# A change to a kernel

A Trainium2 kernel in raw Bass. Each change is traced through the code before it is run; then its result is given, and at the end why.

## The inputs

From the reference program:

~~~python
D_MODEL = 1024
BATCH = 1
SEQ = 128
DEPTH = 2
DEC_BATCH = 1
DEC_SEQ = 256
PAST_LEN = 128
GRID_W = 64
HEAD_DIM = 64
DIFF_HEADS = 4
GQA_HEADS = 8
GQA_KV_HEADS = 2
GQA_GROUP = GQA_HEADS // GQA_KV_HEADS
DIFF_WIDTH = DIFF_HEADS * 2 * HEAD_DIM
GQA_WIDTH = GQA_HEADS * HEAD_DIM
KV_WIDTH = GQA_KV_HEADS * HEAD_DIM
MIX_WIDTH = DIFF_WIDTH + GQA_WIDTH
IN_COLS = 3 * DIFF_WIDTH + GQA_WIDTH + 2 * KV_WIDTH
IN_SPLITS = (DIFF_WIDTH, 2 * DIFF_WIDTH, 3 * DIFF_WIDTH,
             3 * DIFF_WIDTH + GQA_WIDTH, 3 * DIFF_WIDTH + GQA_WIDTH + KV_WIDTH)
D_FF = 2816
N_EXPERTS = 8
TOP_K = 2
N_DENSE = (DEPTH + 1) // 2
N_MOE = DEPTH // 2
Q_BLOCK = 128
ROPE_THETA = 10000.0
EPS = 1e-6
DEEPNORM_ALPHA = (2 * DEPTH) ** 0.25
DEEPNORM_BETA = (8 * DEPTH) ** -0.25
kernel_name = "hybrid_diffusion_diffattn_gqa_moe_step"
~~~

The reference program's inputs, by name, type and shape:

~~~text
x_prompt: float32 [1, 128, 1024]
x_sample: float32 [1, 256, 1024]
cache_a_k: float32 [1, 2, 128, 4, 2, 64]
cache_a_v: float32 [1, 2, 128, 4, 128]
cache_b_k: float32 [1, 2, 128, 2, 64]
cache_b_v: float32 [1, 2, 128, 2, 64]
c: float32 [1, 1024]
c_ctx: float32 [1024]
w_ada: float32 [2, 1024, 6144]
b_ada: float32 [2, 6144]
w_in: float32 [2, 1024, 2304]
w_out: float32 [2, 1024, 1024]
diff_lambda: float32 [2, 4, 64]
diff_subln: float32 [2, 128]
qk_norm_gain: float32 [2, 2, 64]
ln_gain: float32 [2, 2, 1024]
ln_bias: float32 [2, 2, 1024]
w_ffn_gate: float32 [1, 1024, 2816]
w_ffn_up: float32 [1, 1024, 2816]
w_ffn_down: float32 [1, 2816, 1024]
w_router: float32 [1, 1024, 8]
w_moe_gate: float32 [1, 8, 1024, 2816]
w_moe_up: float32 [1, 8, 1024, 2816]
w_moe_down: float32 [1, 8, 2816, 1024]
~~~

## The kernel

This version passes the check below. Parts that the changes do not touch are left out, as marked.

~~~python
import math
from contextlib import ExitStack
import numpy as np
import concourse.bass as bass
from concourse import mybir
F32 = mybir.dt.float32
F32R = mybir.dt.float32r
I32 = mybir.dt.int32
ALU = mybir.AluOpType
ACT = mybir.ActivationFunctionType
AX = mybir.AxisListType.X
P = 128
D = 1024
KD = D // P
DEPTH = 2
NT = 3
HD = 64
DH, GH, GKV = 4, 8, 2
# ... lines 19 to 22 left out
AQ, AK, AV, BQ, BK, BV = 0, DW, 2 * DW, 3 * DW, 3 * DW + GW, 3 * DW + GW + KVW
F = 2816
FC = 256
NCH = F // FC
# ... lines 27 to 30 left out
SCALE = HD ** -0.5
TOKENS = NT * P
CT = 32
# ... lines 34 to 42 left out
C_ID, C_UP, C_ONES = 0, 128, 256
C_COS, C_SIN = 384, 512
C_SEL = 640
C_PIECE = 896
# ... lines 47 to 53 left out
C_END = C_LEVEL + 11
# ... lines 55 to 57 left out
RING = 11
# ... lines 59 to 126 left out
PROJ_HALVES = 14
WEIGHT_PARTS = PROJ_HALVES + 3 * NCH
ACT_PARTS = 8 + 6 + NT
def ada_expands_before(j):
    return [0, 1, 2, 3, 4, 6, 8, 9, 10, 11, 12, 12][j]
def build(nc, x_prompt, x_sample, cache_a_k, cache_a_v, cache_b_k, cache_b_v, c, c_ctx, w_ada,
# ... lines 133 to 136 left out
    with ctx:
# ... lines 138 to 147 left out
        cst = sb("cst", [P, C_END])
        x = sb("x", [P, NT, D])
        hT, hT_parts = sb_two("hT", [P, KD, TOKENS])
# ... lines 151 to 158 left out
        ada_row = sb("ada_row", [P, 512])
        gate2_rows = sb("gate2_rows", [P, 2, 512])
        mod = sb("mod", [P, 4, KD, 2])
        cond_raw = sb("cond_raw", [P, 2, KD])
        cond = small[:, 256:512].rearrange("p (k c) -> p k c", k=KD)
        bada = sb("bada", [P, 512])
# ... lines 165 to 210 left out
        proj_in_hi = scratch_parts[:, 5632:8704].rearrange("p (k t) -> p k t", k=KD)
# ... lines 212 to 221 left out
        ffn_in_hi = o_parts[:, :, :].rearrange("p i d -> p (i d)").rearrange("p (k t) -> p k t", k=KD)
# ... lines 223 to 230 left out
        mixed_end = hT[:, :, :].rearrange("p k t -> p (k t)")[:, 0:D]
# ... lines 232 to 243 left out
        ps = ctx.enter_context(nc.psum_tensor("ps", [P, 8, 512], F32))
# ... lines 245 to 247 left out
        bada_loaded = sem("bada_loaded")
# ... lines 249 to 257 left out
        ada_row_copied = sem("ada_row_copied")
        ada_expanded = sem("ada_expanded")
        ada_exp_copied = sem("ada_exp_copied")
        x_ready = sem("x_ready")
# ... lines 262 to 267 left out
        var_ready = sem("var_ready")
# ... lines 269 to 289 left out
        hidT_rest = sem("hidT_rest")
        weight_hi = sem("weight_hi")
        weight_lo = sem("weight_lo")
        input_hi = sem("input_hi")
        input_lo = sem("input_lo")
        proj_half_used = sem("proj_half_used")
        chunk_done = sem("chunk_done")
        tile_done = sem("tile_done")
        x_turned = sem("x_turned")
        modulated = sem("modulated")
# ... lines 300 to 338 left out
        def ada_piece(l, j):
            src = w_ada[l].rearrange("(p k) n -> p k n", k=KD)[:, :, 512 * j:512 * j + 512]
            gu_plan.append((("w", src, 512), (ada_mm, 12 * l + j + 1)))
        DENSE = NT * NCH
        for l in range(DEPTH):
            for j in range(4):
                ada_piece(l, j)
            for n, (c0, w) in enumerate(PIECE_COLS[m] for m in ORDER):
                src = w_in[l].rearrange("(k p) n -> p k n", p=P)[:, :, c0:c0 + w]
# ... lines 348 to 350 left out
            for n in range(2):
                src = w_out[l].rearrange("(k p) n -> p k n", p=P)[:, :, 512 * n:512 * n + 512]
                gu_plan.append((("w", src, 512), (out_mm, 6 * l + 6)))
            if l == 0:
                for ch in range(NCH):
# ... lines 356 to 363 left out
        first_gu = {0: 0, 1: 19 + NCH}
        dense_gu = 19
        def ln_rows(e):
            return {0: ln_par_first, 1: ln_par_dense, 3: ln_par_end}.get(e, [ln_par[:, 0, :], ln_par[:, 1, :]])
# ... lines 368 to 377 left out
        def proj_half(l, h):
            piece = h // 2 if h < 10 else 5 + (h - 10) // 2
            w = PIECE_COLS[ORDER[piece]][1] if piece < 5 else 512
            k = first_gu[l] + (4 + piece if piece < 5 else 17 + piece - 5)
            c0 = 4 * w * (h % 2)
            hi = out_w_hi if h == PROJ_HALVES - 1 else proj_w_hi[:, h % 3, 0:4 * w]
            return k, gu_ring[:, gu_slot[k], c0:c0 + 4 * w], gu_ring_parts[:, gu_slot[k], c0:c0 + 4 * w], hi
        def ffn_part(q):
            ch, part = divmod(q, 3)
            hi = ffn_w_hi[ch % 2][:, 2048 * part:2048 * part + 2048]
            if part == 2:
# ... lines 389 to 394 stand in the diff
            on = [eng.engine]
            name = f"experts_{eng.engine.name}"
# ... lines 397 to 401 left out
            with nc.body(f"{name}_top", valid_engines=on):
                t = nc.snap(count, min_val=0, max_val=NE - 1)
                variant = eng.value_load(sched[0:1, bass.ds(t, 1)], min_val=0, max_val=last)
                def hint(lo, hi):
                    if lo == hi:
                        ahead.append(eng.mark_branch_hint_location())
                        return
                    mid = (lo + hi) // 2
                    with eng.If(variant < mid + 1):
                        hint(lo, mid)
                    with eng.If(variant > mid):
                        hint(mid + 1, hi)
# ... lines 414 to 430 left out
        def _(sp):
            def load_chunk(slot, wg, wu, ch):
                for a, src in enumerate(gate_up_src(wg, wu, ch)):
                    sp.dma_start(chunk_view(slot)[:, :, a, :], src).then_inc(gu_landed[slot], 16)
            last_user = [None] * GU_SLOTS
            for k, ((kind, src, w), release) in enumerate(gu_plan):
# ... lines 437 to 440 left out
                if kind == "w":
                    for a in range(2):
                        sp.dma_start(piece_view(k, w)[:, 4 * a:4 * a + 4, :],
                                     src[:, 4 * a:4 * a + 4, :]).then_inc(gu_landed[slot], 16)
                else:
                    load_chunk(slot, w_ffn_gate[0], w_ffn_up[0], src)
                    for ch in ([] if src == 0 else [src - 1] if src < NCH - 1 else [src - 1, src]):
                        if ch == 0:
                            sp.wait_ge(out_mm, 6)
                        if ch >= D_SLOTS:
                            sp.wait_ge(chunk_done, ch - D_SLOTS + 1)
                        sp.dma_start(down_view(ch % D_SLOTS), down_src(w_ffn_down[0], ch)).then_inc(
                            d_landed[ch % D_SLOTS], 16)
            def load_granule(t, pos):
                kind, sc, q, _ = granule_of(pos)
                dst, landed = ring[pos % RING], ring_landed[pos % RING]
# ... lines 457 to 462 left out
                else:
                    for f in range(2):
                        r0 = FS * sc + FC * q + P * f
                        sp.dma_start(dst[:, D * f:D * f + D], w_moe_down[0, t][r0:r0 + P, :]).then_inc(landed, 16)
# ... lines 467 to 489 left out
            for i in range(NT):
                sp.wait_ge(out_ready[i], 1)
                dst = y_prompt[0] if i == 0 else y_sample[0][P * (i - 1):P * i, :]
                sp.dma_start(dst, x[:, i, :]).then_inc(y_stored, 16)
            sp.wait_ge(y_stored, 16 * NT)
        @block.gpsimd
        def _(pool):
            n_rstd = [0]
            def rstds(n, width):
                for _ in range(n):
                    n_rstd[0] += 1
                    pool.wait_ge(var_ready, n_rstd[0])
                    pool.tensor_tensor(rstd[:, 0:width], var_in[:, 0:width], neg_half[:, 0:width],
                                       ALU.pow).then_inc(rstd_ready, 1)
            def load_params(l):
                src = [(lam_in[:, :, :], diff_lambda[l].rearrange("a d -> (a d)").partition_broadcast(P)
# ... lines 506 to 513 left out
                for dst, s in src:
                    pool.dma_start(dst, s).then_inc(params_loaded, 16)
            def load_ln(l, which):
                dst = ln_rows(2 * l + which)
                pool.dma_start(dst[0], ln_gain[l, which].partition_broadcast(P)).then_inc(ln_loaded, 16)
                pool.dma_start(dst[1], ln_bias[l, which].partition_broadcast(P)).then_inc(ln_loaded, 16)
            pool.memset(cond[:, :, :], 0.0).then_inc(pads_cleared, 1)
            pool.memset(bada[:, :], 0.0).then_inc(pads_cleared, 1)
# ... lines 522 to 524 left out
            pool.dma_start(bada[0:12, :], b_ada[0].rearrange("(j n) -> j n", n=512)).then_inc(bada_loaded, 16)
            pool.dma_start(cst[:, :], consts).then_inc(first_loaded, 16)
# ... lines 527 to 529 left out
            for l in range(DEPTH):
# ... lines 531 to 544 left out
                pool.wait_ge(x_ready, 6 * l + 3)
                if l == 0:
                    pool.wait_ge(ada_mm, 12)
                    pool.dma_start(bada[0:12, :], b_ada[1].rearrange("(j n) -> j n", n=512)).then_inc(bada_loaded, 16)
                    pool.wait_ge(ada_expanded, 16)
# ... lines 550 to 559 left out
            for i in range(NT):
                n_rstd[0] += 1
                pool.wait_ge(var_ready, n_rstd[0])
# ... lines 563 to 572 left out
        def _(act):
            def copy_ada_row(l, j):
                a = 12 * l + j
                act.wait_ge(ada_mm, a + 1)
                if j >= 10:
                    dst = gate2_rows[:, j - 10, :]
                    if l:
                        act.wait_ge(ada_expanded, 16)
                else:
# ... lines 582 to 588 stand in the diff
                if h == PROJ_HALVES - 1:
                    act.wait_ge(s_mm, UNITS * (l + 1))
                elif h >= 3:
# ... lines 592 to 595 left out
                elif l:
                    act.wait_ge(out_mm, 6 * l)
                act.activation(hi, value, ACT.Copy).then_inc(weight_hi, 1)
            def split_ffn_weight(q):
                ch, part = divmod(q, 3)
                value, _, hi = ffn_part(q)
                if part < 2:
# ... lines 603 to 606 left out
                else:
                    act.wait_ge(d_landed[ch % D_SLOTS], 16 * (ch // D_SLOTS + 1))
# ... lines 609 to 627 stand in the diff
                        if hi is not None:
                            act.wait_ge(hT_dve, 4 * h + kc // 2 + 1)
                            act.activation(hi[:, kc, :], hT[:, kc, :], ACT.Copy).then_inc(input_hi, 1)
                        continue
                    act.wait_ge(xT_mm, 8 * h + kc + 1)
                    act.wait_ge(ada_exp_copied, 16 * l + (12 if which else 4))
                    b = 4 + kc % 2
                    act.activation(hT[:, kc, 0:P], ps[:, b, 0:P], ACT.Identity,
                                   bias=mod[:, 2 * which, kc, 0:1], scale=mod[:, 2 * which + 1, kc, 0:1])
                    act.activation(hT[:, kc, P:TOKENS], ps[:, b, P:TOKENS], ACT.Identity,
                                   bias=mod[:, 2 * which, kc, 1:2],
                                   scale=mod[:, 2 * which + 1, kc, 1:2]).then_inc(hT_act, 1)
                    if hi is not None:
                        act.wait_ge(hT_act, 4 * h + kc // 2 + 1)
                        act.activation(hi[:, kc, :], hT[:, kc, :], ACT.Copy).then_inc(input_hi, 1)
            def copy_qkv(l, place):
                n = ORDER[place]
                c0, w = PIECE_COLS[n]
                for i in range(NT):
                    q = 15 * l + 3 * place + i
                    act.wait_ge(qkv_mm, q + 1)
                    dst, src = qkv[:, i, c0:c0 + w], ps[:, (3 * place + i) % 4, 0:w]
                    if n == 3:
                        dst = dst.rearrange("p (h g d) -> p g h d", g=GKV, d=HD)
                        src = src.rearrange("p (g h d) -> p g h d", g=GKV, d=HD)
                    act.activation(dst, src, ACT.Copy).then_inc(qkv_copied, 1)
            def copy_qt(l, gs):
                for g in gs:
# ... lines 656 to 658 left out
                    dst = {0: qT[:, 0:4, t0:t0 + P], 1: kT[:, 0:4, t0:t0 + P], 3: qT[:, 4:8, t0:t0 + P],
                           4: kT[:, 4:5, t0:t0 + P], "ca": kT[:, 0:4, TOKENS:TOKENS + P],
                           "cb": kT[:, 4:5, TOKENS:TOKENS + P]}[n]
                    m = dst.shape[1]
                    act.activation(dst, ps[:, 4 + g % 4, 0:P * m].rearrange("p (h t) -> p h t", h=m),
                                   ACT.Copy).then_inc(qt_copied, 1)
            def exps(l, v):
# ... lines 666 to 671 left out
                for cc in range(2):
                    ins = act.activation(prob[:, v % 2, cc, 0:nk], ps[:, 2 * (v % 2) + cc, 0:nk], ACT.Exp,
                                         bias=nbias[:, v % 2, cc:cc + 1], scale=SCALE,
                                         accum_out=rsum[:, v % 4, cc:cc + 1])
                ins.then_inc(exp_done, 1)
            def copy_pT(l, v):
# ... lines 678 to 684 left out
                act.activation(pT[:, v % 2, cc, 0:nk], ps[:, 4 + cc, 0:nk], ACT.Copy).then_inc(pT_act, 1)
            def copy_second_gate(l):
                for k in range(12, 16):
                    act.wait_ge(ada_expanded, 16 * l + k + 1)
                    if k == 12:
                        act.wait_ge(var_ready, 15 * l + 12)
                    k4 = k % 4
                    act.activation(gate[:, k4 % 2, 512 * (k4 // 2):512 * (k4 // 2) + 512],
                                   ps[:, 6 + k % 2 if l else k4, :], ACT.Copy).then_inc(ada_exp_copied, 1)
            def copy_hiddenT(s, k, w):
                act.wait_ge(hidT_mm, s + 1)
                dst = (hidT_hi if w == FC else hidT)[:, k % 2, :, :].rearrange("p f t -> p (f t)")[:, 0:w]
                act.activation(dst, ps[:, 6 + k % 2, 0:w], ACT.Copy).then_inc(hidT_copied, 1)
            def silu(s, k, w):
                act.wait_ge(gu_mm, s + 1)
                act.activation(sil[:, k % 2, 0:w], ps[:, 6 + k % 2, 0:w], ACT.Silu).then_inc(sil_ready, 1)
            act.wait_ge(cond_loaded, 32)
# ... lines 702 to 717 stand in the diff
                act.activation(lam_exp[:, :], lam_sum[:, :], ACT.Exp).then_inc(lam_exps, 1)
                if l:
# ... lines 720 to 727 left out
                for v in range(UNITS + 1):
                    if v < UNITS:
                        exps(l, v)
                    if v < 6 and v % 3 == 2:
                        copy_ada_row(l, 4 + v // 3)
                    if v >= 9 and v % 3 == 0:
                        copy_ada_row(l, 3 + v // 3)
# ... lines 735 to 738 left out
                for i in range(NT):
                    for hf in range(2):
                        act.wait_ge(oT_mm, 6 * l + 2 * i + hf + 1)
                        act.activation(proj_in_hi[:, 4 * hf:4 * hf + 4, P * i:P * i + P],
                                       ps[:, 2 * i + hf, :].rearrange("p (k t) -> p k t", k=4),
                                       ACT.Copy).then_inc(input_hi, 1)
                if l == 0:
# ... lines 746 to 753 stand in the diff
                else:
                    silu(0, 0, FC)
                    split_ffn_weight(2)
# ... lines 757 to 767 stand in the diff
                act.activation(h_hi[:, k // 2, 512 * (k % 2):512 * (k % 2) + 512], ps[:, 1 + k, :],
                               ACT.Copy).then_inc(hTok_hi, 1)
# ... lines 770 to 772 left out
            def diag_of(i):
                if i:
                    act.wait_ge(rows_mm, i)
                for q in range(4):
                    ins = act.activation(diag[:, q, :], ident, ACT.Identity, scale=where[:, i, q:q + 1])
                ins.then_inc(diag_ready, 1)
            def first_columns(slots):
                act.activation(hT[:, :, 0:P], hT_all[:, :, slots], ACT.Copy).then_inc(hTg_act, 1)
# ... lines 781 to 783 left out
            for m in range(0, 16, 2):
# ... lines 785 to 790 left out
                act.activation(hT_all[:, m % KD, HALF_SLOTS * (m // KD):HALF_SLOTS * (m // KD) + HALF_SLOTS], ps[:, GATHER_BANKS[m % 4], 0:HALF_SLOTS],
                               ACT.Copy).then_inc(gather_act, 1)
                if m == 2:
                    diag_of(2)
                if m == 4:
                    act.wait_ge(rows_mm, NT)
                    for q in range(4):
                        act.activation(where_rows[q], ps[:, ROW_BANKS[q], 0:TOKENS], ACT.Copy).then_inc(rows_copied, 1)
# ... lines 799 to 805 left out
            def expert(t, ng, tail):
# ... lines 807 to 810 left out
                if w > P:
                    base0 = act.value_load(sched[0:1, bass.ds(t + NE, 1)], min_val=0, max_val=SLOTS_PADDED - w)
                    act.wait_ge(gu_mm, s0)
                    act.activation(hT[:, 0:4, P:w], hT_all[:, 0:4, bass.ds(base0 + P, w - P)], ACT.Copy).then_inc(
# ... lines 815 to 823 left out
                def copy_turned(k):
# ... lines 825 to 827 left out
                    act.activation(hidT_e[:, k % 2, 0:n], ps[:, 6 + k % 2, 0:n], ACT.Copy).then_inc(
# ... lines 829 to 836 left out
                for n, b in enumerate(order):
                    count = 1 if n < blocks - 1 else 4 - blocks
                    if b < ng:
                        act.wait_ge(y_mm, t * 3 + (n + 1))
                        act.activation(y_sb[:, b, 0:512], ps[:, 2 * b, :], ACT.Copy).then_inc(y_act, count)
                    elif tail == 2:
                        act.wait_ge(pick_gT_ready, t * 3 + 3)
                        act.wait_ge(y_mm, t * 3 + (n + 1))
                        act.activation(y_sb[0:64, b, 0:512], ps[0:64, 2 * b, :], ACT.Copy).then_inc(y_act, count)
                    else:
                        act.wait_ge(pick_gT_ready, t * 3 + 3)
                        act.wait_ge(y_mm, t * 3 + (n + 1))
                        for c in range(2):
                            ins = act.activation(y_sb[32 * c:32 * c + 32, b, 256 * c:256 * c + 256],
                                                 ps[32 * c:32 * c + 32, 2 * b, 0:256], ACT.Copy)
                        ins.then_inc(y_act, count)
            expert_loop(act, lambda t, variant: None, expert)
            for i in range(NT):
                act.wait_ge(shift_ready, i + 1)
                act.activation(x[:, i, :], x[:, i, :], ACT.Identity, bias=shift[:, i:i + 1],
                               scale=rstd[:, i:i + 1]).then_inc(normed, 1)
        @block.vector
        def _(dve):
# ... lines 860 to 865 left out
            def rstd_of(width, mean_scale, src, meanwhile=lambda: None):
                dve.tensor_scalar(var_in[:, 0:width], src, mean_scale, EPS, ALU.mult, ALU.add).then_inc(var_ready, 1)
                n_rstd[0] += 1
                meanwhile()
                dve.wait_ge(rstd_ready, n_rstd[0])
            def copy_expansion(l, k):
                dve.wait_ge(ada_expanded, 16 * l + k + 1)
                if k < 4 or 8 <= k < 12:
                    j = k if k < 4 else k - 2
                    s = j // 2 if j < 4 else j // 2 - 1
                    dst = mod[:, s, 4 * (j % 2):4 * (j % 2) + 4, :]
                    ins = dve.tensor_scalar(dst, ps[:, 7, 0:8].rearrange("p (k a) -> p k a", a=2),
# ... lines 878 to 881 left out
                ins.then_inc(ada_exp_copied, 1)
            n_weight, n_input = [0], [0]
            def weight_rest(value, lo, hi):
                n_weight[0] += 1
                dve.wait_ge(weight_hi, n_weight[0])
                dve.tensor_tensor(lo, value, hi.bitcast(F32), ALU.subtract).then_inc(weight_lo, 1)
            def input_rest(dst, value, hi):
# ... lines 889 to 899 stand in the diff
                    dve.wait_ge(xT_mm, 8 * h + kc + 1)
                    b = 4 + kc % 2
                    dve.tensor_scalar(hT[:, kc, 0:P], ps[:, b, 0:P], mod[:, 2 * which + 1, kc, 0:1],
                                      mod[:, 2 * which, kc, 0:1], ALU.mult, ALU.add)
                    dve.tensor_scalar(hT[:, kc, P:TOKENS], ps[:, b, P:TOKENS], mod[:, 2 * which + 1, kc, 1:2],
                                      mod[:, 2 * which, kc, 1:2], ALU.mult, ALU.add).then_inc(hT_dve, 1)
                    if hi is not None:
                        for q in ([0] if kc == 1 else [kc - 2, kc - 1]):
                            input_rest(hT_parts[:, q, :], hT[:, q, :], hi[:, q, :])
                if hi is not None:
                    input_rest(hT_parts[:, KD - 1, :], hT[:, KD - 1, :], hi[:, KD - 1, :])
            def rope(i, c0, heads):
# ... lines 912 to 916 left out
                cos = cst[:, C_COS + HD * (i - 1):C_COS + HD * i].unsqueeze(1).broadcast_to([P, heads, HD])
                sin = cst[:, C_SIN + HD * (i - 1):C_SIN + HD * i].rearrange("p (a s d) -> p a s d", a=2, s=2)
# ... lines 919 to 1002 left out
            def norm_part(l, v):
# ... lines 1004 to 1011 left out
                elif step == 1:
                    link(dve.tensor_reduce(var_in[:, 0:DH], sq, AX, ALU.add))
                    dve.tensor_scalar(var_in[:, 0:DH], var_in[:, 0:DH], 1.0 / (2 * HD), EPS, ALU.mult,
                                      ALU.add).then_inc(var_ready, 1)
                elif step == 2:
# ... lines 1017 to 1020 left out
                else:
                    lam_init = 0.8 - 0.6 * math.exp(-0.3 * l)
# ... lines 1023 to 1038 stand in the diff
                    link(dve.scalar_tensor_tensor(out=x_rows, in0=x_rows, scalar=ALPHA, in1=product,
                                                  op0=ALU.mult, op1=ALU.add))
                    for a in range(2):
                        ins = dve.bn_stats(stats[:, a, :], x[:, i, 512 * a:512 * a + 512])
                    link(ins)
                    link(dve.bn_aggr(mv[:, :], stats[:, :, :]))
                    rstd_of(1, 1.0, mv[:, 1:2], lambda: meanwhile(i))
                    link(dve.tensor_scalar(x[:, i, :], x[:, i, :], mv[:, 0:1], rstd[:, 0:1],
                                           ALU.subtract, ALU.mult))
                    link(dve.tensor_tensor(x[:, i, :], x[:, i, :], gain, ALU.mult))
# ... lines 1049 to 1054 stand in the diff
                                  ALU.mult).then_inc(hid_ready, 1)
            link(dve.memset(neg_half[:, :], -0.5))
            link(dve.memset(var_in[:, :], 1.0))
            dve.wait_ge(first_loaded, 48)
            for l in range(DEPTH):
                if l == 0:
# ... lines 1061 to 1068 stand in the diff
                weight_rest(*proj_half(l, 4)[1:])
                for i in range(NT):
                    post(l, 3, i)
# ... lines 1072 to 1097 left out
                for i in range(NT):
                    for hf in range(2):
                        part = (slice(None), slice(4 * hf, 4 * hf + 4), slice(P * i, P * i + P))
                        input_rest(hT_parts[part], ps[:, 2 * i + hf, :].rearrange("p (k t) -> p k t", k=4),
                                   proj_in_hi[part])
                if l == 0:
                    weight_rest(*ffn_part(0))
# ... lines 1105 to 1112 stand in the diff
                    ffn_mul(0, 0, FC)
                    weight_rest(*ffn_part(2))
                    for s in range(1, DENSE + 1):
                        if s:
                            dve.wait_ge(hidT_copied, s)
                            b = (s - 1) % 2
                            dve.tensor_tensor(hidT_lo[:, b, :, :],
# ... lines 1120 to 1132 stand in the diff
            dve.tensor_tensor(expo[:, :, :], logit[:, :, :], top[:, :].unsqueeze(2).broadcast_to([P, NT, NE]),
                              ALU.subtract).then_inc(top_ready, 1)
            pr3 = pair[:, :].rearrange("p (i e f) -> p i e f", i=NT, e=NE)
# ... lines 1136 to 1142 left out
            low = cst[:, C_LOW:C_LOW + 64]
# ... lines 1144 to 1267 left out
            def expert(t, ng, tail):
# ... lines 1269 to 1274 left out
                if w > P:
                    dve.wait_ge(gu_mm, s0)
                    dve.tensor_copy(hT[:, 4:8, P:w], hT_all[:, 4:8, bass.ds(base0 + P, w - P)]).then_inc(hTg_rest_dve, 1)
# ... lines 1278 to 1323 left out
            def variance(i):
# ... lines 1325 to 1329 left out
                dve.tensor_scalar(var_in[:, i:i + 1], mv_end[:, i, 1:2], 1.0, EPS, ALU.mult, ALU.add).then_inc(var_ready, 1)
# ... lines 1331 to 1353 left out
        def _(pe):
            def ada_rows(l, j, k, chunks=range(KD)):
# ... lines 1356 to 1378 stand in the diff
                    if k < 8:
                        pe.wait_ge(ada_row_copied, 12 * l + 4 + half + 1)
                        row = ada_row[:, :]
                    else:
                        pe.wait_ge(ada_row_copied, 12 * l + 12)
                        row = gate2_rows[:, half, :]
                    if k < 12 or l:
                        pe.wait_ge(ada_exp_copied, 16 * l + (k if k < 13 else k - 1))
# ... lines 1387 to 1399 stand in the diff
                for kc in range(KD):
                    if kc >= 2:
                        pe.wait_ge(hT_dve if kc % 2 else hT_act, 4 * h + kc // 2)
                    for i in range(NT):
                        ins = pe.transpose(ps[:, 4 + kc % 2, P * i:P * i + P], x[:, i, P * kc:P * kc + P], ident)
                    ins.then_inc(xT_mm, 1)
                    if routed and kc >= 2:
                        logits(kc - 2)
                pe.wait_ge(hT_act, 4 * h + 4)
                if routed:
                    logits(KD - 2)
                pe.wait_ge(hT_dve, 4 * h + 4)
                if routed:
                    logits(KD - 1).then_inc(logit_mm, 1)
            def logits(kc):
                for i in range(NT):
                    ins = pe.matmul(ps[:, i, 0:NE], hT[:, kc, P * i:P * i + P], w_rt[:, kc, :],
# ... lines 1417 to 1424 left out
            def project_half(l, h, banks, before, done):
                _, _, lo, hi = proj_half(l, h)
                w = lo.shape[1] // 4
                lo = lo.rearrange("p (k n) -> p k n", k=4)
                hi = hi.rearrange("p (k n) -> p k n", k=4)
                pe.wait_ge(weight_lo, WEIGHT_PARTS * l + h + 1)
                for i in range(NT):
                    before(i)
                    for q in range(4):
                        kc = 4 * (h % 2) + q
                        t = slice(P * i, P * i + P)
                        ins = split_products(ps[:, banks[i], 0:w], proj_in_hi[:, kc, t], hT_parts[:, kc, t], hi[:, q, :],
# ... lines 1437 to 1439 left out
                    elif i == NT - 1:
                        ins.then_inc(proj_half_used, 1)
            def project(l, n):
                def bank_free(i):
# ... lines 1444 to 1449 stand in the diff
            def turn_qk(l, gs):
                for g in gs:
# ... lines 1452 to 1454 left out
                    elif n in (0, 1):
# ... lines 1456 to 1458 left out
                    for m in range(1 if n in (4, "cb") else 4):
                        src = {0: qkv[:, i, AQ + P * m:AQ + P * m + P], 1: qkv[:, i, AK + P * m:AK + P * m + P],
# ... lines 1461 to 1463 left out
                        ins = pe.transpose(ps[:, 4 + g % 4, P * m:P * m + P], src, ident)
                    ins.then_inc(qt_mm, 1)
            def scores(l, v):
                u = UNITS * l + v
                i, pr = tile_of_unit(v)
                k0, nk = (0, P) if i == 0 else (P, 3 * P)
                if v >= 2:
                    pe.wait_ge(exp_done, u - 1)
                for cc in range(2):
                    ins = pe.matmul(ps[:, 2 * (v % 2) + cc, 0:nk], qT[HD * cc:HD * cc + HD, pr, P * i:P * i + P],
                                    kT[HD * cc:HD * cc + HD, min(pr, 4), k0:k0 + nk], start=True, stop=True)
# ... lines 1475 to 1508 left out
            def gate_up(s, half):
                ch, i = divmod(s, NT)
                _, lo, hi = ffn_part(3 * ch + half)
                lo = lo.rearrange("p (k n) -> p k n", k=4)
                hi = hi.rearrange("p (k n) -> p k n", k=4)
                t = slice(P * i, P * i + P)
                for q in range(4):
                    kc = 4 * half + q
                    ins = split_products(ps[:, 6 + s % 2, :], ffn_in_hi[:, kc, t], hT_parts[:, kc, t], hi[:, q, :],
# ... lines 1518 to 1525 left out
            def down(s):
                ch, i = divmod(s, NT)
                lo, hi = [w.rearrange("p (f n) -> p f n", f=2) for w in ffn_part(3 * ch + 2)[1:]]
                pe.wait_ge(hidT_rest, s + 1)
                for n in range(2):
                    c = slice(512 * n, 512 * n + 512)
                    for f in range(2):
                        ins = split_products(ps[:, 2 * i + n, :], hidT_hi[:, s % 2, f, :], hidT_lo[:, s % 2, f, :],
                                             hi[:, f, c], lo[:, f, c], ch == 0 and f == 0, ch == NCH - 1 and f == 1)
                return ins
            pe.wait_ge(silu_done, 1)
# ... lines 1537 to 1548 stand in the diff
                    turn_qk(l, gs)
                pe.wait_ge(qkv_copied, 15 * l + 15)
                pe.wait_ge(qt_copied, NGROUPS * (l + 1))
                scores(l, 0)
                for v in range(UNITS + 2):
# ... lines 1554 to 1556 left out
                    if q < 2 and r == 1:
                        ada_rows(l, 4 + q, k0 + 9 + q)
                    if 2 <= q < 8 and r:
                        ada_rows(l, 4 + q, k0 + 9 + q, range(4 * (r - 1), 4 * r))
# ... lines 1561 to 1564 left out
                    if q < 2 and r == 2:
                        ada_expand(l, EXPAND_OF[4 + q][0])
                    if q and r == 0:
                        for k in EXPAND_OF[3 + q][-1:]:
                            ada_expand(l, k)
                pe.wait_ge(o_copied, UNITS * (l + 1))
                for i in range(NT):
                    for hf in range(2):
                        for m in range(4):
# ... lines 1574 to 1580 stand in the diff
                    for n in range(2):
                        for kc in range(KD):
                            _, _, lo, hi = proj_half(l, 10 + 2 * n + kc // 4)
                            c = slice(512 * (kc % 4), 512 * (kc % 4) + 512)
                            ins = split_products(ps[:, 2 * i + n, :], proj_in_hi[:, kc, t], hT_parts[:, kc, t], hi[:, c],
# ... lines 1586 to 1592 stand in the diff
                    pe.wait_ge(router_loaded, 16)
                    turn_x(l, 1)
                    pe.wait_ge(ada_exp_copied, 32)
                if l == 0:
                    for s in range(DENSE + 1):
                        ch, i = divmod(s, NT)
                        if s < DENSE:
                            if i == 0:
                                pe.wait_ge(weight_lo, PROJ_HALVES + 3 * ch + 2)
                            if s >= 2:
                                pe.wait_ge(hidT_rest, s - 1)
                            if s < NT:
                                pe.wait_ge(input_lo, 14 + s + 1)
                            gate_up(s, 0)
                        if s == 0:
                            pe.wait_ge(modulated, 2)
                            for k in range(12, 16):
                                ada_expand(l, k)
# ... lines 1611 to 1619 stand in the diff
                            pe.wait_ge(modulated, 3)
                        if s:
# ... lines 1622 to 1624 left out
                            ins = down(s - 1)
                            if pi == NT - 1:
# ... lines 1627 to 1632 stand in the diff
                    ins = pe.transpose(ps[:, 1 + k, P * m:P * m + P], hT[:, 4 * hf + m, P * i:P * i + P], ident)
                ins.then_inc(hTok_mm, 1)
            def rows_of(i):
                pe.wait_ge(diag_ready, i + 1)
                for q in range(4):
                    ins = pe.matmul(ps[:, ROW_BANKS[q], P * i:P * i + P], cst[:, C_ONES:C_ONES + P], diag[:, q, :],
# ... lines 1639 to 1643 left out
            for i in range(NT):
                for b in range(i):
                    pe.matmul(ps[:, 0, 32 + NE * i:32 + NE * i + NE], cst[:, C_ONES:C_ONES + P], chosen[:, b, :],
                              start=(b == 0), stop=False)
                pe.matmul(ps[:, 0, 32 + NE * i:32 + NE * i + NE], cst[:, C_UP:C_UP + P], chosen[:, i, :],
                          start=(i == 0), stop=True)
            for i in range(NT):
                ins = pe.matmul(ps[:, 0, 64:64 + NE], cst[:, C_ONES:C_ONES + P], chosen[:, i, :],
# ... lines 1652 to 1657 left out
            for hf in range(2):
                pe.wait_ge(pick_ready, hf + 1)
                for kc in range(KD):
# ... lines 1661 to 1663 left out
                    for n, i in enumerate((2, 0, 1)):
                        for part in (h_hi, h_lo):
                            if m == 0 and part is h_lo:
                                pe.wait_ge(hTok_lo, (3, 5, 6)[n])
                            ins = pe.matmul(ps[:, GATHER_BANKS[m % 4], 0:HALF_SLOTS], part[:, i, P * kc:P * kc + P],
# ... lines 1669 to 1829 left out
~~~

## The check

Each version is built for the chip and then run in the instruction-level simulator with its race detector on. The run must end, and the outputs must be finite and agree with the reference within bounds. A version can fail by a data race, a semaphore race, a deadlock, NaN or inf, wrong values, a read of memory that it has not written, or a refusal by the build. The simulator fills memory that was never written with NaN and refuses most reads of bytes that still belong to an earlier tile.

## Change 1, to the kernel above

~~~diff
--- before.py
+++ after.py
@@ -389,6 +389,8 @@
                 return d_ring[:, ch % D_SLOTS, :], d_ring_parts[:, ch % D_SLOTS, :], hi
             k, c = gu_slot[dense_gu + ch], slice(2048 * part, 2048 * part + 2048)
             return gu_ring[:, k, c], gu_ring_parts[:, k, c], hi
+        def piece_bank(l, j):
+            return [0, 1, 7, 6][j] if l and j < 4 else 7
         def parts_at(s):
             return [3] if s == 1 else [4, 5] if s == 2 else [s + 3] if s + 3 < DENSE else []
         def expert_loop(eng, at_top, run):
@@ -582,7 +584,7 @@
                     dst = ada_row[:, :]
                     if a:
                         act.wait_ge(ada_expanded, 16 * l + ada_expands_before(j))
-                act.activation(dst, ps[:, 7, :], ACT.Copy).then_inc(ada_row_copied, 1)
+                act.activation(dst, ps[:, piece_bank(l, j), :], ACT.Copy).then_inc(ada_row_copied, 1)
             def split_proj_weight(l, h):
                 k, value, _, hi = proj_half(l, h)
                 act.wait_ge(gu_landed[gu_slot[k]], gu_value[k])
@@ -609,19 +611,25 @@
                     if ch >= 2:
                         act.wait_ge(chunk_done, ch - 1)
                 act.activation(hi, value, ACT.Copy).then_inc(weight_hi, 1)
-            def modulate_tile(i):
+            def copy_columns(j):
+                act.wait_ge(ada_expanded, 16 + j + 1)
+                act.activation(mod[:, j // 2, 4 * (j % 2):4 * (j % 2) + 4, :],
+                               ps[:, piece_bank(1, j), 0:8].rearrange("p (k a) -> p k a", a=2), ACT.Identity,
+                               bias=cst[:, C_ONES:C_ONES + 1] if j >= 2 else 0.0).then_inc(ada_exp_copied, 1)
+            def modulate_tile(l, i):
                 cd = min(i, 1)
-                act.wait_ge(x_turned, i + 1)
-                act.wait_ge(ada_exp_copied, 12)
+                s, hi = (0, proj_in_hi) if l else (1, ffn_in_hi)
+                act.wait_ge(x_turned, NT * l + i + 1)
+                act.wait_ge(ada_exp_copied, 20 if l else 12)
                 for kc in range(KD):
                     src = ps[:, 2 * i + kc // 4, P * (kc % 4):P * (kc % 4) + P]
-                    ins = act.activation(hT[:, kc, P * i:P * i + P], src, ACT.Identity, bias=mod[:, 2, kc, cd:cd + 1],
-                                         scale=mod[:, 3, kc, cd:cd + 1])
+                    ins = act.activation(hT[:, kc, P * i:P * i + P], src, ACT.Identity, bias=mod[:, 2 * s, kc, cd:cd + 1],
+                                         scale=mod[:, 2 * s + 1, kc, cd:cd + 1])
                 ins.then_inc(modulated, 1)
-                act.wait_ge(modulated, i + 1)
-                act.activation(ffn_in_hi[:, :, P * i:P * i + P], hT[:, :, P * i:P * i + P], ACT.Copy).then_inc(input_hi, 1)
+                act.wait_ge(modulated, NT * l + i + 1)
+                act.activation(hi[:, :, P * i:P * i + P], hT[:, :, P * i:P * i + P], ACT.Copy).then_inc(input_hi, 1)
             def modulate(l, which):
-                h = l + which
+                h = l
                 hi = None if which else proj_in_hi
                 for kc in range(KD):
                     if kc % 2:
@@ -702,16 +710,16 @@
             act.wait_ge(pads_cleared, 2)
             act.activation(cond[:, :, 0:2], cond_raw[:, :, :].rearrange("p a k -> p k a"), ACT.Silu).then_inc(silu_done, 1)
             for l in range(DEPTH):
-                for j in range(4):
-                    copy_ada_row(l, j)
-                    if l:
-                        act.wait_ge(ada_expanded, 16 + j + 1)
-                        act.activation(mod[:, j // 2, 4 * (j % 2):4 * (j % 2) + 4, :],
-                                       ps[:, 7, 0:8].rearrange("p (k a) -> p k a", a=2), ACT.Identity,
-                                       bias=cst[:, C_ONES:C_ONES + 1] if j >= 2 else 0.0).then_inc(ada_exp_copied, 1)
+                if l == 0:
+                    for j in range(4):
+                        copy_ada_row(l, j)
                 split_proj_weight(l, 0)
                 split_proj_weight(l, 1)
-                modulate(l, 0)
+                if l == 0:
+                    modulate(l, 0)
+                else:
+                    for i in range(NT):
+                        modulate_tile(1, i)
                 split_proj_weight(l, 2)
                 act.wait_ge(params_loaded, 112 * (l + 1))
                 act.wait_ge(lam_sums, l + 1)
@@ -746,8 +754,8 @@
                     act.wait_ge(stored, 64)
                     split_ffn_weight(0)
                     split_ffn_weight(1)
-                    modulate_tile(0)
-                    modulate_tile(1)
+                    modulate_tile(0, 0)
+                    modulate_tile(0, 1)
                 copy_second_gate(l)
                 if l:
                     modulate(l, 1)
@@ -757,11 +765,17 @@
                     for s in range(1, DENSE + 1):
                         copy_hiddenT(s - 1, s - 1, FC)
                         if s == 1:
-                            modulate_tile(2)
+                            modulate_tile(0, 2)
                         for q in parts_at(s):
                             split_ffn_weight(q)
                         if s < DENSE:
                             silu(s, s, FC)
+                        if s == DENSE - 1:
+                            copy_ada_row(1, 0)
+                    for j in range(4):
+                        copy_columns(j)
+                        if j < 3:
+                            copy_ada_row(1, j + 1)
             act.wait_ge(stored, 128)
             for n, k in enumerate(HALF_ORDER):
                 act.wait_ge(hTok_mm, n + 1)
@@ -889,11 +903,11 @@
                 n_input[0] += 1
                 dve.wait_ge(input_hi, n_input[0])
                 dve.tensor_tensor(dst, value, hi.bitcast(F32), ALU.subtract).then_inc(input_lo, 1)
-            def tile_rest(i):
+            def tile_rest(l, i):
                 part = (slice(None), slice(None), slice(P * i, P * i + P))
-                input_rest(hT_parts[part], hT[part], ffn_in_hi[part])
+                input_rest(hT_parts[part], hT[part], (proj_in_hi if l else ffn_in_hi)[part])
             def modulate(l, which):
-                h = l + which
+                h = l
                 hi = None if which else proj_in_hi
                 dve.wait_ge(ada_exp_copied, 16 * l + (12 if which else 4))
                 for kc in range(1, KD, 2):
@@ -1023,16 +1037,17 @@
                     link(dve.scalar_tensor_tensor(out=v3, in0=v3, scalar=1.0 - lam_init,
                                                   in1=subln[:, :].unsqueeze(1).broadcast_to([P, DH, 2 * HD]),
                                                   op0=ALU.mult, op1=ALU.mult))
-            def residual(l, which, source, waits, between=lambda i: None, meanwhile=lambda i: None):
+            def residual(l, which, source, waits, between=lambda i: None, meanwhile=lambda i: None,
+                         tiles=range(NT)):
                 e = 2 * l + which
                 gain, bias = ln_rows(e)
                 dve.wait_ge(ln_loaded, 32 * (e + 1))
                 if which:
                     dve.wait_ge(ada_exp_copied, 16 * (l + 1))
-                for i in range(NT):
+                for i in tiles:
                     waits(i)
                     cd = 0 if i == 0 else 1
-                    product = {0: source(i), 3: mixed_end.rearrange("p (a n) -> p a n", a=2)}.get(
+                    product = {0: source(i), 1: source(i), 3: mixed_end.rearrange("p (a n) -> p a n", a=2)}.get(
                         e, mixed.rearrange("p (a n) -> p a n", a=2))
                     x_rows = x[:, i, :].rearrange("p (a n) -> p a n", a=2)
                     link(dve.tensor_tensor(product, source(i), gate[:, cd, :].rearrange("p (a n) -> p a n", a=2), ALU.mult))
@@ -1049,6 +1064,10 @@
                     dve.tensor_tensor(x[:, i, :], x[:, i, :], bias, ALU.add).then_inc(x_ready, 1)
                     dve.wait_ge(x_ready, 3 * e + i + 1)
                     between(i)
+            def dense_norm(tiles):
+                residual(0, 1, lambda i: ps[:, 2 * i:2 * i + 2, :],
+                         lambda i: dve.wait_ge(tile_done, i + 1) if i < NT - 1 else dve.wait_ge(chunk_done, NCH),
+                         tiles=tiles)
             def ffn_mul(s, k, w):
                 dve.wait_ge(sil_ready, s + 1)
                 dve.tensor_tensor(hid[:, k % 2, 0:w], sil[:, k % 2, 0:w], ps[:, 6 + k % 2, w:2 * w],
@@ -1061,8 +1080,14 @@
                     for k in range(4):
                         copy_expansion(l, k)
                 weight_rest(*proj_half(l, 0)[1:])
+                if l:
+                    tile_rest(1, 0)
                 weight_rest(*proj_half(l, 1)[1:])
-                modulate(l, 0)
+                if l == 0:
+                    modulate(l, 0)
+                else:
+                    tile_rest(1, 1)
+                    tile_rest(1, 2)
                 weight_rest(*proj_half(l, 2)[1:])
                 lam(l)
                 weight_rest(*proj_half(l, 3)[1:])
@@ -1105,8 +1130,8 @@
                     weight_rest(*ffn_part(1))
                 residual(l, 0, lambda i: ps[:, 2 * i:2 * i + 2, :],
                          lambda i: dve.wait_ge(out_mm, 6 * l + 2 * i + 2),
-                         lambda i: tile_rest(0) if l == 0 and i == 1 else None,
-                         lambda i: tile_rest(1) if l == 0 and i == 2 else None)
+                         lambda i: tile_rest(0, 0) if l == 0 and i == 1 else None,
+                         lambda i: tile_rest(0, 1) if l == 0 and i == 2 else None)
                 if l:
                     modulate(l, 1)
                 else:
@@ -1120,13 +1145,14 @@
                                               ps[:, 6 + b, 0:FC].rearrange("p (f t) -> p f t", f=2),
                                               hidT_hi[:, b, :, :].bitcast(F32), ALU.subtract).then_inc(hidT_rest, 1)
                         if s == 1:
-                            tile_rest(2)
+                            tile_rest(0, 2)
                         for q in parts_at(s):
                             weight_rest(*ffn_part(q))
+                        if s == DENSE - 1:
+                            dense_norm([0])
                         if s < DENSE:
                             ffn_mul(s, s, FC)
-                    residual(l, 1, lambda i: ps[:, 2 * i:2 * i + 2, :],
-                             lambda i: dve.wait_ge(tile_done, i + 1) if i < NT - 1 else dve.wait_ge(chunk_done, NCH))
+                    dense_norm([1, 2])
             dve.wait_ge(logit_mm, 1)
             link(dve.tensor_copy(logit[:, :, :], ps[:, 0:NT, 0:NE]))
             link(dve.tensor_reduce(top[:, :], logit[:, :, :], AX, ALU.max))
@@ -1356,23 +1382,27 @@
                 a = 12 * l + j
                 if chunks[0] == 0:
                     pe.wait_ge(gu_landed[gu_slot[k]], gu_value[k])
-                    if a:
+                    if l and j < 2:
+                        pe.wait_ge(var_ready, 13)
+                    elif l and j < 4:
+                        pe.wait_ge(hidT_rest, DENSE)
+                    elif a:
                         pe.wait_ge(ada_row_copied, a)
                         pe.wait_ge(ada_exp_copied, 16 * l + ada_expands_before(j))
                 w = piece_view(k)
                 for kc in chunks:
                     g = CT * (kc % 4)
-                    pe.matmul(ps[g:g + CT, 7, :], cond[:, kc, :], w[:, kc, :], start=(kc < 4),
+                    pe.matmul(ps[g:g + CT, piece_bank(l, j), :], cond[:, kc, :], w[:, kc, :], start=(kc < 4),
                               stop=(kc >= 4 and kc < KD - 1))
                 if chunks[-1] == KD - 1:
-                    pe.matmul(ps[3 * CT:3 * CT + 2, 7, :], cst[:, C_PIECE + 2 * j:C_PIECE + 2 * j + 2], bada[:, :],
+                    pe.matmul(ps[3 * CT:3 * CT + 2, piece_bank(l, j), :], cst[:, C_PIECE + 2 * j:C_PIECE + 2 * j + 2], bada[:, :],
                               start=False, stop=True).then_inc(ada_mm, 1)
             def ada_expand(l, k):
                 if k < 4 or 8 <= k < 12:
                     j = k if k < 4 else k - 2
                     pe.wait_ge(ada_row_copied, 12 * l + j + 1)
                     for q in range(4):
-                        ins = pe.matmul(ps[:, 7, 2 * q:2 * q + 2], ada_row[:, P * q:P * q + P],
+                        ins = pe.matmul(ps[:, piece_bank(l, j), 2 * q:2 * q + 2], ada_row[:, P * q:P * q + P],
                                         cst[:, C_PART:C_PART + 2], start=True, stop=True)
                 else:
                     half, cd = k % 4 // 2, k % 2
@@ -1387,13 +1417,15 @@
                     ins = pe.matmul(ps[:, 7 if k < 12 else 6 + k % 2 if l else k % 4, :], cst[:, C_SEL + P * cd:C_SEL + P * cd + P], row,
                                     start=True, stop=True)
                 ins.then_inc(ada_expanded, 1)
-            def turn_x_tile(i):
-                pe.wait_ge(x_ready, i + 1)
+            def turn_x_tile(l, i):
+                pe.wait_ge(x_ready, 2 * NT * l + i + 1)
+                if l and i == 0:
+                    pe.wait_ge(ada_exp_copied, 18)
                 for kc in range(KD):
                     ins = pe.transpose(ps[:, 2 * i + kc // 4, P * (kc % 4):P * (kc % 4) + P], x[:, i, P * kc:P * kc + P], ident)
                 ins.then_inc(x_turned, 1)
             def turn_x(l, which):
-                h = l + which
+                h = l
                 if h:
                     pe.wait_ge(x_ready, 3 * (2 * l + which))
                 routed = l == 1 and which == 1
@@ -1444,6 +1476,8 @@
                     q = 3 * n + i
                     if q >= 4:
                         pe.wait_ge(qkv_copied, 15 * l + q - 3)
+                    if l and n == 0:
+                        pe.wait_ge(input_lo, ACT_PARTS + i + 1)
                 for half in range(2):
                     project_half(l, 2 * n + half, [(3 * n + i) % 4 for i in range(NT)],
                                  bank_free if half == 0 else lambda i: None, qkv_mm)
@@ -1537,12 +1571,16 @@
             pe.wait_ge(first_loaded, 48)
             for l in range(DEPTH):
                 k0 = first_gu[l]
-                pe.wait_ge(bada_loaded, 16 * (l + 1))
-                for j in range(4):
-                    ada_rows(l, j, k0 + j)
-                    ada_expand(l, j)
-                turn_x(l, 0)
-                pe.wait_ge(input_lo, ACT_PARTS * l + 8)
+                if l == 0:
+                    pe.wait_ge(bada_loaded, 16)
+                    for j in range(4):
+                        ada_rows(l, j, k0 + j)
+                        ada_expand(l, j)
+                    turn_x(l, 0)
+                    pe.wait_ge(input_lo, 8)
+                else:
+                    for i in range(NT):
+                        turn_x_tile(1, i)
                 pe.wait_ge(params_loaded, 112 * (l + 1))
                 for n, gs in enumerate(QT_AFTER):
                     project(l, n)
@@ -1574,7 +1612,7 @@
                             ins = pe.transpose(ps[:, 2 * i + hf, P * m:P * m + P],
                                                o[:, i, P * (4 * hf + m):P * (4 * hf + m) + P], ident)
                         ins.then_inc(oT_mm, 1)
-                pe.wait_ge(input_lo, ACT_PARTS * l + 14)
+                pe.wait_ge(input_lo, (ACT_PARTS + NT if l else 8) + 6)
                 pe.wait_ge(weight_lo, WEIGHT_PARTS * l + PROJ_HALVES)
                 for i in range(NT):
                     t = slice(P * i, P * i + P)
@@ -1586,7 +1624,7 @@
                                                  lo[:, c], kc == 0, kc == KD - 1)
                         ins.then_inc(out_mm, 1)
                     if l == 0 and i:
-                        turn_x_tile(i - 1)
+                        turn_x_tile(0, i - 1)
                 if l:
                     for k in range(12, 16):
                         ada_expand(l, k)
@@ -1611,9 +1649,15 @@
                         if s:
                             turn_hidden(s - 1, s - 1)
                         if s == 1:
-                            turn_x_tile(2)
+                            turn_x_tile(0, 2)
                         if s < DENSE:
                             gate_up(s, 1)
+                        if s == DENSE - 1:
+                            pe.wait_ge(bada_loaded, 32)
+                            ada_rows(1, 0, first_gu[1])
+                        if s == DENSE:
+                            ada_expand(1, 0)
+                            ada_rows(1, 1, first_gu[1] + 1)
                         if s == 1:
                             pe.wait_ge(ada_exp_copied, 16)
                         if s == 2:
@@ -1627,6 +1671,11 @@
                                 ins.then_inc(chunk_done, 1)
                             elif pc == NCH - 1:
                                 ins.then_inc(tile_done, 1)
+                    ada_expand(1, 1)
+                    ada_rows(1, 2, first_gu[1] + 2)
+                    ada_rows(1, 3, first_gu[1] + 3)
+                    ada_expand(1, 2)
+                    ada_expand(1, 3)
             def turn_back(k):
                 i, hf = divmod(k, 2)
                 for m in range(4):
~~~

### Trace

1. The hunks, in order.
- `piece_bank` is new: layer 1, j = 0..3 gives PSUM banks 0, 1, 7, 6; every other piece gives bank 7. `copy_ada_row` reads through it.
- ACT: new `copy_columns(j)` (bank to `mod`, `ada_exp_copied`). `modulate_tile(l, i)` gains a layer, using `x_turned`, `modulated` and `input_hi`. `modulate` sets `h = l`.
- ACT main: layer 1 drops its column prologue and calls `modulate_tile(1, i)`. The dense loop gains `copy_ada_row(1, ..)` and `copy_columns`.
- DVE: `tile_rest(l, i)`. `residual` gains `tiles`, and for e = 1 its product goes in place into PSUM. `dense_norm([0])` runs at s = DENSE-1 and `dense_norm([1, 2])` after the loop. Layer 1 uses `tile_rest(1, i)`.
- PE: `ada_rows` waits on `var_ready` or `hidT_rest` for layer 1. `turn_x_tile(l, i)` waits on `x_ready`. `project` and the output projection change their `input_lo` waits. The layer 1 ada work moves into the dense loop.

2. Bank 0 and bank 1 reuse. DENSE = 3·11 = 33. `down(s)` writes banks `2 * i + n`, so tile 0 owns banks 0 and 1. `tile_done` rises when `pc == NCH - 1` and the tile is not the last: `down(30)` at PE trip s = 31 gives 1, `down(31)` at s = 32 gives 2. DVE trip s = 32 runs `dense_norm([0])`, which needs `tile_done` 1.
`down(30)` needs `hidT_rest` 31, set in DVE trip 31, so there is no cycle here. `ada_rows(1, 0)` waits `var_ready` 13. `copy_second_gate` waits `15*l + 12` before it overwrites the gate, which fits 12 up to the first residual's end and 15 per layer. The 13th is then tile 0 of the dense norm, issued by `rstd_of` after the linked reads of the product. Banks 0 and 1 are free by then.

3. In-place product. For e = 1 the product is `source(i)`, fp32 in PSUM, written by VectorE. The Trainium skill's PSUM page allows 4-byte VectorE writes and at most one PSUM tensor input. The multiply reads PSUM plus `gate` in SBUF; the `scalar_tensor_tensor` reads `x_rows` in SBUF plus the PSUM product. Both are legal.

4. Trip s = 32 for deadlock. PE: `gate_up(32, 0)`, `turn_hidden(31)`, `gate_up(32, 1)`, then `bada_loaded` 32. Pool's second `bada` DMA needs only `x_ready` 3 and `ada_mm` 12, both long met. `ada_rows(1, 0)` then waits `var_ready` 13, and DVE reaches that without needing `down(31)`. ACT issues `silu(32)` before `copy_ada_row(1, 0)`, so `ffn_mul(32)` is not held by it. `copy_ada_row(1, 0)` waits `ada_mm` 13 and `ada_expanded` 16. No cycle.

5. Trip s = 33 and the tail.
- `ada_expand(1, 0)` waits `ada_row_copied` 13 and writes bank 0. `ada_rows(1, 1)` writes bank 1. `down(32)` uses banks 4 and 5.
- ACT: `copy_columns(0)` waits 17; `copy_ada_row(1, 1)` waits `ada_mm` 14 and `ada_expanded` 17, which protects `ada_row`.
- After the loop `ada_expand(1, 1)` waits 14. `ada_rows(1, 2)` and `(1, 3)` wait `hidT_rest` 33, which follows the last reads of banks 7 and 6.
- `copy_ada_row(1, 2)` waits 18, `copy_ada_row(1, 3)` waits 19, and `copy_columns(3)` waits 20. `ada_exp_copied` ends at 20, as `modulate_tile(1, i)` wants.
The ring slots for plan entries 30 and 31 depend on `GU_SLOTS` and the release lines, which are left out. That stays open and does not decide.

6. Does `turn_x_tile(1, i)` wait for the right norm? The line is `pe.wait_ge(x_ready, 2 * NT * l + i + 1)`. For l = 0 it gives 1, 2, 3. For l = 1 it gives 7, 8, 9.
The producer is the last line of `residual`, `dve.tensor_tensor(x[:, i, :], x[:, i, :], bias, ALU.add).then_inc(x_ready, 1)`, followed by `dve.wait_ge(x_ready, 3 * e + i + 1)`.
With e = `2 * l + which`, the residuals produce: e = 0 gives 1..3; e = 1, the dense norm, gives 4..6; e = 2, layer 1's first residual, gives 7..9. The x of layer 1's start is complete at 6.
So the wait for tile 0 is for 7, a value that belongs to `residual(1, 0)`.

7. Could something else raise `x_ready` above 6 by then? Three independent printed waits agree on three per residual. The removed path used `turn_x(1, 0)` with `3 * (2 * l + which)` = 6. `turn_x(1, 1)` uses 9. Pool uses `6 * l + 3`, that is 3 and 9. DVE's own wait after each increment is also exact only with one increment per tile. An extra increment in unseen lines would make these waits early by a tile. The count is 6 when layer 1 begins.

8. Can the 7th increment come while PE waits? `residual(1, 0)` tile 0 calls `waits(0)`, `dve.wait_ge(out_mm, 6 * l + 2 * i + 2)` = 8. `out_mm` 7 and 8 are produced by PE's layer 1 output projection, later in PE's own stream than `turn_x_tile(1, 0)`.
DVE also stops sooner: after `weight_rest(*proj_half(1, 0)[1:])` comes `tile_rest(1, 0)`, which waits `input_hi`. That comes from ACT's `modulate_tile(1, 0)`, which waits `x_turned` 3·1 + 0 + 1 = 4, and `x_turned` 4 is incremented by the stuck `turn_x_tile(1, 0)`.
PE waits on DVE, DVE on ACT, ACT on PE. The cycle is closed on every schedule.

9. Remaining counts.
- `input_lo`: layer 0 gives 8 + 6 + 3 = 17 = `ACT_PARTS`. Layer 1's tiles give 18, 19, 20, matching `ACT_PARTS + i + 1`; the output wait is 17 + 3 + 6 = 26, which fits.
- `modulate` with `h = l` in layer 1 gives `hT_act` from 4 and `xT_mm` from 8. `turn_x` also uses `h = l`, so these agree.
- `modulated` for layer 1 reaches 4..6 with waits `NT + i + 1`, consistent.
- `turn_x_tile(1, 0)` waits `ada_exp_copied` 18 before it overwrites banks 0 and 1, after `copy_columns(0)` and `copy_columns(1)`.

10. Weighing. The bank reuse, in-place product and moved ada pieces close on the printed waits, apart from the unseen slot count, whose fault would also be a hang. The `x_ready` threshold in `turn_x_tile(1, 0)` is 7 where only 6 can be reached, and the seventh depends on PE itself. The forecast is a deadlock at the start of layer 1, with PE, ACT and DVE waiting on each other.

Verdict before the run: it deadlocks (chance of passing: 3 in 100).

### Result

The version deadlocked.

~~~text
DeadlockException: Deadlock detected!
simulate(): machine quiescent with 21 timeline(s) still parked — deadlock:
  core 0 I-1434: parked on SemWait { wait: SyncWait { sync_type: semaphore, id: 156, ant_name: Some("x_turned"), wait_mode: sem_ge_imm, wait_value: Some(4), wait_reg: None }, receive_overhead_ns: 4 }
  core 0 I-181: parked on SemWait { wait: SyncWait { sync_type: semaphore, id: 123, ant_name: Some("qkv_mm"), wait_mode: sem_ge_imm, wait_value: Some(18), wait_reg: None }, receive_overhead_ns: 0 }
  core 0 I-4339: parked on SemWait { wait: SyncWait { sync_type: semaphore, id: 151, ant_name: Some("input_hi"), wait_mode: sem_ge_imm, wait_value: Some(18), wait_reg: None }, receive_overhead_ns: 7 }
  core 0 I-740: parked on SemWait { wait: SyncWait { sync_type: semaphore, id: 126, ant_name: Some("var_ready"), wait_mode: sem_ge_imm, wait_value: Some(16), wait_reg: None }, receive_overhead_ns: 35 }
[cut]
~~~

## Trying a fix

Steps 6 and 8 found it: `x_turned` 4 is ACT's wait in `modulate_tile(1, 0)`, and `input_hi` 18 is DVE's in `tile_rest(1, 0)`. PE's `x_ready` 7 falls in the cut. The dense norm yields 4..6, so the factor must be `NT * l`.

~~~diff
--- before.py
+++ after.py
@@ -1419,5 +1419,5 @@
                 ins.then_inc(ada_expanded, 1)
             def turn_x_tile(l, i):
-                pe.wait_ge(x_ready, 2 * NT * l + i + 1)
+                pe.wait_ge(x_ready, NT * l + i + 1)
                 if l and i == 0:
                     pe.wait_ge(ada_exp_copied, 18)
~~~

The thresholds become 4, 5 and 6, which `dense_norm` reaches without PE's layer 1 work; layer 0 keeps 1, 2 and 3. Tile 0 may now be turned and modulated into `proj_in_hi` while DVE still norms tiles 1 and 2. If `ln_par_dense` or another operand shares those scratch bytes in left-out lines, a race would show. Left-out waits on the renumbered `hT_act` or `hT_dve` could also hang. The printed counts agree, so a pass is more likely. Chance of passing: 77 in 100.

The patched version passed the check.

The pass confirms the threshold, and the patch cures the fault without giving up any part of the change. The feared clash over `proj_in_hi` and the `hT_act` hang, both guesses at left-out lines, did not appear. "Without PE's layer 1 work" is false for tiles 1 and 2: `down(31)` and `down(32)` follow `ada_rows(1, 0, first_gu[1])` in PE's queue. The patched version was not run on a chip.

## Why change 1 failed

A semaphore wait never ends when its only producer itself waits for work that lies behind that wait on the waiting engine's queue; the rule follows from the code. Before the change, layer 1 entered through `turn_x(1, 0)`, whose `3 * (2 * l + which)` asked for 6, a count reached before layer 1. A chip would hang as well (not run), since its engines synchronize only through semaphores.

The trace in hindsight. The forecast of a deadlock was right. Steps 6 and 8 decided it and hold: first the threshold against the reachable count, then the closed cycle of engines. Step 1 is wrong that the dense loop gains `copy_columns` and that the layer 1 ada work moves into that loop: the `copy_columns` calls with `copy_ada_row(1, 1)` to `(1, 3)`, and on PE `ada_expand(1, 1)` to `(1, 3)` with `ada_rows` for pieces 2 and 3, come after the loop, and pieces 4 and up stay in layer 1. Step 5's open doubt, that the "ring slots for plan entries 30 and 31" depend on left-out lines, is settled for the simulator, since the patched version ends with that plan unchanged. Step 2's count for the dense norm agrees with Pool parked on `var_ready` 16, which fits 15 increments in layer 0; some of those come from left-out lines.

To carry over. When a wait's threshold is worked out anew for another place in the kernel, count the increments made by all producers before that point, and check that the producer of the awaited value does not itself depend on work that comes after the wait on the same engine.
